# A change to a kernel

A Trainium2 kernel in raw Bass. Each change is traced through the code before it is run; then its result is given, and at the end why.

## The inputs

From the reference program:

~~~python
D_MODEL = 1024
BATCH = 1
SEQ = 512
DEPTH = 2
N_META = 16
CHUNK = 128
PAD = CHUNK - N_META
EPS = 1e-6
SSD_HEADS = 16
SSD_HEAD_DIM = 64
SSD_D_INNER = SSD_HEADS * SSD_HEAD_DIM
SSD_GROUPS = 2
SSD_HEADS_PER_GROUP = SSD_HEADS // SSD_GROUPS
SSD_STATE = 128
SSD_CONV = 4
SSD_CONV_CH = SSD_D_INNER + 2 * SSD_GROUPS * SSD_STATE
MLA_HEADS = 16
MLA_NOPE = 64
MLA_ROPE = 32
MLA_V = 64
MLA_Q_RANK = 384
MLA_KV_RANK = 256
ROPE_BASE = 10000.0
IN_SPLITS = (SSD_D_INNER, SSD_CONV_CH, SSD_HEADS, MLA_Q_RANK, MLA_KV_RANK, MLA_ROPE)
D_IN = sum(IN_SPLITS)
AB_WIDTH = SSD_D_INNER + MLA_HEADS * MLA_V
LRU_WIDTH = 1280
LRU_BLOCKS = 10
LRU_BLOCK = LRU_WIDTH // LRU_BLOCKS
LRU_CONV = 4
LRU_C = 8.0
D_FF = 4 * D_MODEL
N_EVEN = (DEPTH + 1) // 2
N_ODD = DEPTH // 2
kernel_name = 'hybrid_ssd_mla_rglru_sandwich_meta'
~~~

The reference program's inputs, by name, type and shape:

~~~text
x: float32 [1, 512, 1024]
meta_tokens: float32 [16, 1024]
mix_pre_g: float32 [2, 1024]
mix_post_g: float32 [2, 1024]
mlp_pre_g: float32 [2, 1024]
mlp_post_g: float32 [2, 1024]
w_up: float32 [2, 1024, 4096]
w_down: float32 [2, 4096, 1024]
w_in: float32 [1, 1024, 3248]
ssd_conv_w: float32 [1, 4, 1536]
ssd_conv_b: float32 [1, 1536]
ssd_dt_bias: float32 [1, 16]
ssd_a_log: float32 [1, 16]
ssd_d: float32 [1, 16]
ssd_norm_g: float32 [1, 1024]
mla_q_norm_g: float32 [1, 384]
mla_w_q_up: float32 [1, 384, 1536]
mla_kv_norm_g: float32 [1, 256]
mla_w_kv_up: float32 [1, 256, 2048]
w_out_ab: float32 [1, 2048, 1024]
rg_w_x: float32 [1, 1024, 1280]
rg_w_y: float32 [1, 1024, 1280]
rg_conv_w: float32 [1, 4, 1280]
rg_conv_b: float32 [1, 1280]
rg_w_a: float32 [1, 10, 128, 128]
rg_b_a: float32 [1, 1280]
rg_w_i: float32 [1, 10, 128, 128]
rg_b_i: float32 [1, 1280]
rg_lambda: float32 [1, 1280]
rg_w_out: float32 [1, 1280, 1024]
~~~

## The kernel

This version passes the check below. Parts that the changes do not touch are left out, as marked.

~~~python
from contextlib import ExitStack
import concourse.bass as bass
from concourse import mybir
F32 = mybir.dt.float32
F32R = mybir.dt.float32r
ACT = mybir.ActivationFunctionType
ALU = mybir.AluOpType
AX = mybir.AxisListType
P = 128
D = 1024
KT = D // P
SEQ = 512
META = 16
T = META + SEQ
# ... lines 15 to 17 left out
INNER = 1024
XBC = 1536
DT_COL = INNER + XBC
CQ_COL = DT_COL + 16
CKV_COL = CQ_COL + 384
KR_COL = CKV_COL + 256
HEADS = 16
# ... lines 25 to 30 left out
PACK_A = {"mix_pre_g": (0, 16), "mix_post_g": (16, 16), "mlp_pre_g": (32, 16), "mlp_post_g": (48, 16),
          "ssd_conv_w": (64, 48), "ssd_conv_b": (112, 12)}
PACK_B = {"ssd_norm_g": (0, 8), "mla_q_norm_g": (8, 3), "mla_kv_norm_g": (11, 2), "rg_conv_w": (13, 40),
          "rg_conv_b": (53, 10), "rg_b_a": (63, 10), "rg_b_i": (73, 10), "rg_lambda": (83, 10)}
ROWS_A, ROWS_B = 124, 93
CONSTS = 4 + 1 + len(PACK_A) + len(PACK_B) + 3
# ... lines 37 to 43 stand in the diff
for _n, _k, _, _ in STREAM:
    FIRST[_n] = _b
    _b += _k
BLOCKS = _b
_of = [row for row in STREAM for _ in range(row[1])]
def landed(b):
    return 16 * sum(_of[i][2] for i in range(b % 2, b + 1, 2))
# ... lines 51 to 63 stand in the diff
def build(nc, A, out):
    with ExitStack() as ctx:
        def sem(name):
            return ctx.enter_context(nc.semaphore(name))
        TB = 4 * T
        base = (nc.sbuf_base + 31) // 32 * 32
        def at(name, tile, shape, dt=F32, extra=0):
            return nc.alloc_sbuf_tensor_at(name, shape, dt, offset=base + tile * TB + extra)
        H = at("h_res", 0, [P, KT, T])
        RAW = at("w_raw", 8, [P, 2, 2048])
# ... lines 74 to 76 left out
        RS = at("rstd", Z0, [P, T])
        SQA = at("sq_sum", Z0 + 1, [P, T])
        SQT = at("sq_tmp", Z0 + 2, [P, 2, T])
        TMP = at("tmp", Z0 + 4, [P, 2, T])
        U0 = Z0 + 6
        UHI = at("u_hi", U0, [P, 16, T], F32R)
        ULO = at("u_lo", U0 + 16, [P, 16, T], F32R)
# ... lines 84 to 87 left out
        M = at("mix_out", M0, [P, KT, T])
# ... lines 89 to 93 left out
        CS = at("rope_cs", C0 + 1, [P, T])
        VA = at("vec_a", C0 + 2, [P, ROWS_A])
        VB = at("vec_b", C0 + 2, [P, ROWS_B], F32, 512)
        heads_in = at("heads_in", C0 + 2, [P, 2, HEADS], F32, 1024)
        expA = at("exp_a", C0 + 2, [P, HEADS], F32, 1152)
        dskip = at("d_skip", C0 + 2, [P, KT], F32, 1216)
        dtb = at("dt_bias", C0 + 2, [HEADS, 1], F32, 1248)
        cl = at("lru_c", C0 + 2, [P, LT], F32, 1280)
        eps = at("eps", C0 + 2, [P, 1], F32, 1600)
        LAM = at("lam_work", C0 + 2, [P, 4, LT], F32, 1440)
        assert base + (C0 + 4) * TB <= nc.sbuf_usable_end, (base, C0)
        XN = at("x_rows", U0, [P, 4, D])
        MN = at("meta_rows", U0 + 8, [META, D])
        PKA = at("pack_a", U0 + 10, [ROWS_A, P])
        PKB = at("pack_b", U0 + 10, [ROWS_B, P], F32, 512)
        C5 = at("latent_raw", U0, [P, 5, T])
        MISC = at("misc", U0 + 5, [P, T])
        CACC = at("conv_acc", U0 + 6, [P, 2, T])
# ... lines 112 to 117 stand in the diff
        DTC = at("dt_work", U0, [HEADS, 4, T])
        YT = at("ssd_y", U0 + 1, [P, KT, P])
        XS = at("ssd_chunk", U0 + 3, [P, 12, P])
        DTT = at("ssd_dt", U0 + 6, [P, 5, HEADS])
        DA = at("ssd_da", U0 + 6, [P, 5, HEADS], F32, 320)
        DTE = at("ssd_to_end", U0 + 6, [P, HEADS], F32, 640)
        CD = at("ssd_chunk_decay", U0 + 6, [P, HEADS], F32, 704)
        ACS = at("ssd_acs", U0 + 6, [P, HEADS], F32, 768)
        DAC = at("ssd_da_chunk", U0 + 6, [P, HEADS], F32, 832)
        MT = at("ssd_mt", U0 + 28, [P, HEADS, P])
        E = at("ssd_decay", A0, [P, HEADS, P])
        ER = at("ssd_exp", A0 + 4, [P, HEADS, P])
        HST = at("ssd_state", A0 + 8, [P, HEADS, VD])
        XDT = at("ssd_xdt", A0 + 10, [P, HEADS, VD])
        XDE = at("ssd_xde", A0 + 12, [P, HEADS, VD])
# ... lines 133 to 161 left out
        def sg(name):
            if name not in made:
                made[name] = ctx.enter_context(nc.semaphore(name))
            return made[name]
        def step(name, what):
            return sg(("pre_" if name.startswith("prep") else "norm_") + what)
        def g_tile(q, w, rows=slice(0, P)):
            return PS[rows, 2 * q:2 * q + 2, 0:w // 2]
        def two(ap):
            if len(ap.shape) == 3:
                return ap.rearrange("p o (h t) -> p (o h) t", h=2)
            return ap.rearrange("p (h t) -> p h t", h=2)
        def vec(name, j):
            if name in PACK_A:
                return VA[:, bass.ds(PACK_A[name][0] + j, 1)]
            return VB[:, bass.ds(PACK_B[name][0] + j, 1)]
# ... lines 178 to 203 left out
        def _(sp):
            for c in range(4):
                sp.dma_start(XN[:, c, :], A["x"][0, P * c:P * (c + 1), :]).then_inc(sg("x_landed"), 16)
            def wait_slot(b):
                sp.wait_ge(sg("w_hi_made"), b - 1)
                sp.wait_ge(sg("w_lo_made"), b - 1)
            def put(s, src, k=KT):
                m = src.shape[1]
# ... lines 212 to 238 stand in the diff
                landed_s = sg(f"w_landed_{s}")
                q = RAW[:, s, 0:768].rearrange("p (k h c) -> p k h c", k=3, h=2)
                kv = RAW[:, s, 768:1280].rearrange("p (v k h c) -> p v k h c", v=2, k=2, h=2)
                hs = bass.ds(pair * 2, 2)
                for k in range(3):
                    sp.dma_start(q[:, k, :, 0:96], wq[:, k, hs, :]).then_inc(landed_s, 16)
                    sp.dma_start(q[:, k, :, 96:112], wq[:, k, hs, 80:96]).then_inc(landed_s, 16)
                    sp.dma_start(q[:, k, :, 112:128], wq[:, k, hs, 64:80]).then_inc(landed_s, 16)
                for k in range(2):
                    for v in range(2):
                        sp.dma_start(kv[:, v, k], wkv[:, k, hs, VD * v:VD * (v + 1)]).then_inc(landed_s, 16)
            b0 = FIRST["att"]
            with sp.Fori(0, 4) as i:
                for s in range(2):
                    wait_slot(i * 2 + b0 + s)
                    put_heads((b0 + s) % 2, i * 2 + s)
            b0 = FIRST["wout"]
            with sp.Fori(0, 4) as i:
                for s in range(2):
                    wait_slot(i * 2 + b0 + s)
                    put((b0 + s) % 2, A["w_out_ab"][0, D * s:D * (s + 1), bass.ds(i * 256, 256)])
            def mlp(layer):
                b0 = FIRST[f"mlp{layer}"]
                for f in range(2):
                    with sp.Fori(0, 4) as i:
                        for s in range(2):
                            wait_slot(i * 2 + b0 + 16 * f + s)
                            put((b0 + s) % 2, A["w_up"][layer, :, bass.ds(i * 512 + DFF // 2 * f + 256 * s, 256)])
                    with sp.Fori(0, 4) as i:
                        for s in range(2):
                            wait_slot(i * 2 + b0 + 16 * f + 8 + s)
# ... lines 270 to 276 left out
            b0 = FIRST["lru"]
            names = ("rg_w_x", "rg_w_y")
            for s in range(2):
                wait_slot(b0 + s)
                put((b0 + s) % 2, A[names[s]][0, :, 0:256])
            sp.wait_ge(sg("fuse_term"), 2 * KT)
            for s in range(2):
                put_gates(s, s)
            with sp.Fori(1, LT // 2) as i:
                for s in range(2):
                    wait_slot(i * 2 + b0 + s)
                    put((b0 + s) % 2, A[names[s]][0, :, bass.ds(i * 256, 256)])
                for s in range(2):
                    sp.wait_ge(sg("gw_hi_made"), i * 2 + s - 1)
                    sp.wait_ge(sg("gw_lo_made"), i * 2 + s - 1)
                    put_gates(s, i * 2 + s)
            b0 = FIRST["rgo"]
            with sp.Fori(0, 4) as i:
                for s in range(2):
                    wait_slot(i * 2 + b0 + s)
                    put((b0 + s) % 2, A["rg_w_out"][0, :, bass.ds(i * 256 + P * s, P)], k=LT)
            mlp(1)
            for c in range(4):
                sp.wait_ge(sg("out_rows_act"), c + 1)
                sp.wait_ge(sg("out_rows_dve"), c + 1)
                sp.dma_start(out[0, P * c:P * (c + 1), :], OUTN[:, c, :]).then_inc(sg("out_stored"), 16)
            sp.wait_ge(sg("out_stored"), 64)
# ... lines 304 to 309 stand in the diff
            def sums(first, n, c0):
                with pool.Fori(0, n // 2) as i:
                    for s in range(2):
                        pool.wait_ge(sg("m_squared"), i * 2 + first + s + 1)
                        pool.wait_ge(sg("m_summed"), i * 2 + first + s + 2)
                        pool.tensor_tensor(SQA[:, c0:T], SQA[:, c0:T], SQT[:, s, c0:T], ALU.add
                                           ).then_inc(sg("m_summed"), 1)
            def residual(u, c0):
                for k in range(KT):
                    pool.wait_ge(sg("fuse_term"), KT * u + k + 1)
                    pool.tensor_tensor(H[:, k, c0:T], H[:, k, c0:T], TMP[:, k % 2, c0:T], ALU.add
# ... lines 321 to 324 left out
            def squares_up(first, c0):
                with pool.Fori(0, 8) as i:
                    for s in range(2):
                        pool.wait_ge(sg("g_evac"), i * 2 + first + s + 3)
                        pool.tensor_tensor(SQT[:, s, c0:T], TMP[:, s, c0:T], TMP[:, s, c0:T], ALU.mult
                                           ).then_inc(sg("up_square"), 1)
            def ssd(c, it=None):
# ... lines 332 to 338 left out
                if c > 0:
                    pool.wait_ge(sg("ssd_cd"), v)
                    pool.wait_ge(sg("ssd_y_mm"), v)
                    pool.tensor_tensor(HST[:, :, :], HST[:, :, :], CD[:, :].unsqueeze(2).to_broadcast([P, HEADS, VD]),
                                       ALU.mult).then_inc(sg("ssd_state_decayed"), 1)
                pool.wait_ge(sg("ssd_y_out"), v)
                z = Z[:, :, bass.ds(t0, L)]
                pool.tensor_tensor(z, z, YT[:, :, 0:L], ALU.mult).then_inc(sg("ssd_y_done"), 1)
            pool.wait_ge(sg("sqa_zero"), 1)
            pool.memset(XRAW[:, :, 0:3], 0.0).then_inc(sg("halo_ready"), 1)
            pool.wait_ge(sg("d_skip_ready"), 2)
            pool.wait_ge(sg("z_ready"), 8)
# ... lines 351 to 355 left out
            pool.wait_ge(step("yn", "ss"), 5 + KT)
# ... lines 357 to 373 left out
            def lru_input_gated(j):
                for s in range(2):
                    pool.wait_ge(sg("lru_i"), j * 2 + (s + 2))
                    pool.tensor_tensor(IG[:, s, :], IG[:, s, :], LACC[:, s, :], ALU.mult).then_inc(sg("lru_ix"), 1)
# ... lines 378 to 389 left out
        def _(act):
            landed_c = sg("consts_landed")
            for name, dst in (("c_ident", ident), ("c_neg", neg), ("c_triu", triu), ("c_cs", CS)):
                act.dma_start(dst[:, :], A[name]).then_inc(landed_c, 16)
            act.dma_start(MN[:, :], A["meta_tokens"]).then_inc(landed_c, 16)
            for pack, dst in ((PACK_A, PKA), (PACK_B, PKB)):
                for name, (row, n) in pack.items():
                    src = A[name]
                    src = src.rearrange("a b c -> (a b c)") if len(src.shape) == 3 else src.rearrange("a b -> (a b)")
                    act.dma_start(dst[row:row + n, :], src.rearrange("(n p) -> n p", p=P)).then_inc(landed_c, 16)
            act.dma_start(heads_in[:, 0, :], A["ssd_a_log"].to_broadcast([P, HEADS])).then_inc(landed_c, 16)
            act.dma_start(heads_in[:, 1, :], A["ssd_d"].to_broadcast([P, HEADS])).then_inc(landed_c, 16)
            act.dma_start(dtb[:, :], A["ssd_dt_bias"].rearrange("a b -> b a"), allow_slow_non_contiguous=True
                          ).then_inc(landed_c, 16)
            def split(b, i=0, turns=1):
                at_b = placed(b, i, turns)
                if at_b:
                    s, n, landed_at, free_at = at_b
                    act.wait_ge(sg(f"w_landed_{s}"), landed_at)
                    act.wait_ge(sg("w_used"), free_at)
                    act.activation(WHI[:, s, 0:n], RAW[:, s, 0:n], ACT.Copy).then_inc(sg("w_hi_made"), 1)
            for tau in range(5):
                t0, L = CHUNKS[tau]
                act.wait_ge(sg("x_turned"), 2 * tau + 1)
# ... lines 414 to 419 stand in the diff
                for k in range(KT):
                    if after:
                        act.wait_ge(sg("fuse_h"), t - KT + k + 1)
                    act.activation(AHI[:, k, c0:T], H[:, k, c0:T], ACT.Identity, scale=vec(name, KT * layer + k)
                                   ).then_inc(step(name_u, "hi"), 1)
# ... lines 425 to 428 left out
                act.activation(two(RS[:, c0:T]), g_tile(2, T - c0), ACT.Sqrt, scale=1.0 / D, bias=eps[:, :]).then_inc(step(name_u, "root"), 1)
            act.wait_ge(sg("vecs_ready"), 2)
            act.wait_ge(sg("x_in_act"), 5)
            act.wait_ge(sg("x_in_dve"), 5)
            act.wait_ge(sg("ones_ready"), 2)
# ... lines 434 to 479 stand in the diff
                act.wait_ge(sg(f"{name}_step"), 2)
                act.activation(x[:, 2, :], x[:, 1, :], ACT.Exp).then_inc(sg(f"{name}_act"), 1)
# ... lines 482 to 487 stand in the diff
                t0, L, v = chunk(c, it)
                act.wait_ge(sg("ssd_r_mm"), v)
                if c > 0:
                    act.wait_ge(sg("ssd_y_mm"), v - 1)
# ... lines 492 to 502 left out
                if ahead:
# ... lines 504 to 506 left out
                    stage(META if c == 0 else it * P + (META + P), P)
            act.wait_ge(sg("xbc_ready"), 12)
            act.wait_ge(sg("k_rope"), 1)
            act.wait_ge(sg("dt_turned"), 1)
            stage(0, META)
            ssd(0)
            with act.Fori(0, 3) as it:
# ... lines 514 to 520 stand in the diff
                        act.copy(KB[rows, s, h, :], KRS[64:96, :]).then_inc(sg("k_rope_placed"), 1)
            act.activation(ident_r[:, :], ident[:, :], ACT.Copy).then_inc(sg("mask_r"), 1)
            act.activation(neg_r[:, :], neg[:, :], ACT.Copy).then_inc(sg("mask_r"), 1)
            def keys_out(i, s):
                act.wait_ge(sg("tile_done"), i * 6 + (3 * s + DONE["att"] + 3))
                act.copy(two(KB[0:64, s, 0, :]), g_tile(3, T, slice(0, 64))).then_inc(sg("k_first"), 1)
                act.copy(two(KB[0:64, s, 1, :]), g_tile(3, T, slice(64, 128))).then_inc(sg("k_ready"), 1)
            def values_out(i, s):
                act.wait_ge(sg("w_used"), i * 2 + (s + FIRST["att"] + 3))
# ... lines 530 to 533 left out
            def att_high(i, s):
                act.wait_ge(sg("o_mm"), i * 20 + (10 * s + 10))
                act.activation(UHI[:, bass.ds(i * 2 + (s + KT), 1), META:T], PS[:, 4 + s:5 + s, :], ACT.Copy
# ... lines 537 to 566 left out
            def square(t, m, s, c0, i):
                act.wait_ge(sg("g_evac"), i * 2 + t + s + 3)
# ... lines 569 to 584 left out
            def post_root(u, c0):
                act.wait_ge(sg("fuse_ss"), u + 1)
                act.activation(two(RP[:, c0:T]), g_tile(2, T - c0), ACT.Sqrt, scale=1.0 / D, bias=eps[:, :]).then_inc(sg("fuse_root"), 1)
            def mlp(layer, c0):
                b0, t0 = FIRST[f"mlp{layer}"], G_FIRST[f"mlp{layer}"]
                for f in range(2):
                    with act.Fori(0, 4) as i:
                        for s in range(2):
                            for q in range(2):
                                n = i * 4 + 2 * s + q
                                act.wait_ge(sg("g_evac"), n + t0 + 24 * f + 3)
# ... lines 596 to 618 left out
            def lru_tap3(i, s):
                if not isinstance(i, int) or i > 0:
                    act.wait_ge(sg("lru_ix"), i * 2 + (s - 1))
                act.wait_ge(sg("g_evac"), i * 4 + s + t_lru + 3)
                act.activation(LACC[:, s, :], LRAW[:, s, 3:T + 3], ACT.Identity, scale=vec("rg_conv_w", i * 2 + s + 30),
                               bias=vec("rg_conv_b", i * 2 + s)).then_inc(sg("lconv_tap3"), 1)
# ... lines 625 to 627 left out
            def lru_gates(i):
                for s in range(2):
# ... lines 630 to 633 left out
                    act.activation(two(IG[:, s, :]), g_tile(3, T), ACT.Sigmoid, bias=vec("rg_b_i", n)).then_inc(sg("lru_i"), 1)
# ... lines 635 to 644 left out
            def lru_roots(j):
                for s in range(2):
                    act.wait_ge(sg("lru_q"), j * 2 + (s + 1))
                    act.activation(TH[:, s, :], TH[:, s, :], ACT.Sqrt, scale=-1.0).then_inc(sg("lru_root"), 1)
            def lru_gelu(j):
                for s in range(2):
                    act.wait_ge(sg("g_evac"), j * 4 + (s + 2 + t_lru + 3))
# ... lines 652 to 696 left out
        def _(pe):
            pe.sem_inc(sg("w_used"), 2)
            pe.wait_ge(sg("consts_landed"), 16 * CONSTS)
            for tau in range(5):
# ... lines 701 to 703 left out
                for j in range(2):
                    if tau >= 2:
                        pe.wait_ge(sg("x_in_dve" if j else "x_in_act"), tau - 1)
                    for k in range(4):
                        cols = slice(P * (4 * j + k), P * (4 * j + k + 1))
                        src = XN[:, tau - 1, cols] if tau else MN[:, cols]
# ... lines 710 to 714 left out
            def sum_squares(name, n, c0=0):
                w = (T - c0) // 2
                t, _ = BEFORE[name]
                for k in range(n):
                    pe.wait_ge(step(name, "sq"), t + k + 1)
                    for h in range(2):
                        mm = pe.matmul(PS[:, 4 + h, 0:w], ones[:, :], SQT[:, k % 2, c0 + h * w:c0 + (h + 1) * w],
                                       start=(k == 0), stop=(k == n - 1))
                    mm.then_inc(step(name, "ss"), 1)
            def product(q, ks, weight, x, c0=0, first=True, last=True, banks=None):
                w = (T - c0) // 2
                for k in ks:
                    (whi, wlo), (xhi, xlo) = weight(k), x(k)
                    for p, (a, b) in enumerate(((whi, xhi), (whi, xlo), (wlo, xhi))):
# ... lines 729 to 736 left out
            def weights(s, m, width=256, ks=KT, base=0):
                def get(k):
                    c = base + k % ks * width + m * P
                    return WHI[:, s, c:c + P], WLO[:, s, c:c + P]
                return get
# ... lines 742 to 751 stand in the diff
                w = (T - c0) // 2
                before, _ = BEFORE[name]
                take(b)
                pe.wait_ge(sg("g_evac"), t + 2)
                if before:
                    pe.wait_ge(sg("fuse_root"), BEFORE[name][1])
                for k in range(KT):
# ... lines 759 to 763 left out
                    pe.wait_ge(step(name, "lo"), before + k + 1)
                    for q in range(2):
                        mm = product(q, [k], weights(b % 2, q), normed, c0, first=(k == 0), last=(k == KT - 1))
                        if k == KT - 1:
# ... lines 768 to 781 stand in the diff
                t0, L = CHUNKS[tau]
                mm = pe.transpose(PS[0:L, 7, HEADS * tau:HEADS * (tau + 1)], DTC[:, 0, t0:t0 + L],
                                  ident[0:HEADS, 0:HEADS])
            mm.then_inc(sg("dt_turned"), 1)
            def decay_sums(c, it, v_before):
# ... lines 787 to 790 left out
                for h in range(HEADS):
# ... lines 792 to 841 left out
            pe.wait_ge(step("kvn", "lo"), 5)
# ... lines 843 to 958 left out
            def down(b, t, c0, i, ready=None):
                for s in range(2):
# ... lines 961 to 964 left out
                    for q in range(2):
                        if s == 0:
                            pe.wait_ge(sg("g_evac"), i * 2 + t + q + 1)
# ... lines 968 to 979 left out
            def mlp(layer, c0):
                b0, t0 = FIRST[f"mlp{layer}"], G_FIRST[f"mlp{layer}"]
# ... lines 982 to 993 left out
            down(FIRST["wout"], G_FIRST["wout"], 0, 0, lambda: (pe.wait_ge(sg("att_lo"), 8), pe.wait_ge(sg("meta_lo"), 8)))
# ... lines 995 to 999 left out
            b0, t0 = FIRST["lru"], G_FIRST["lru"]
            def lru_turn(i):
                if isinstance(i, int):
                    first_block("prep2", b0, t0)
                    pe.wait_ge(step("prep2", "root"), 3)
# ... lines 1005 to 1007 left out
                for s in range(2):
                    pe.wait_ge(sg("g_evac"), i * 4 + t0 + 2 + s + 1)
# ... lines 1010 to 1026 left out
            for ks in (range(LT - 2), range(LT - 2, LT)):
                for s in range(2):
                    if ks[0] == 0:
                        take(b + s)
                        pe.wait_ge(sg("g_evac"), t + s + 1)
# ... lines 1032 to 1037 left out
            with pe.Fori(1, 4) as i:
                for s in range(2):
                    take(b + s, i)
                    pe.wait_ge(sg("g_evac"), i * 2 + t + s + 1)
# ... lines 1042 to 1058 left out
        def _(dve):
            dve.sem_inc(sg("g_evac"), 2)
            def split(b, i=0, turns=1):
                at_b = placed(b, i, turns)
                if at_b:
                    s, n, _, free_at = at_b
                    dve.wait_ge(sg("w_hi_made"), free_at)
                    dve.tensor_tensor(WLO[:, s, 0:n], RAW[:, s, 0:n], WHI[:, s, 0:n].bitcast(F32), ALU.subtract
                                      ).then_inc(sg("w_lo_made"), 1)
# ... lines 1068 to 1084 left out
            def rstd(name, dst, c0=0):
                root, n = (step(name, "root"), BEFORE[name][1] + 1) if name in BEFORE else (sg("fuse_root"), int(name[4:]) + 1)
                dve.wait_ge(root, n)
                dve.reciprocal(dst[:, c0:T], dst[:, c0:T]).then_inc(sg("rstd_made"), 1)
                rstd.made += 1
                dve.wait_ge(sg("rstd_made"), rstd.made)
            rstd.made = 0
            def low_part(u, k, name, layer, c0):
                dve.wait_ge(step(f"prep{u}", "hi"), KT * u + k + 1)
                dve.scalar_tensor_tensor(out=ALO[:, k, c0:T], in0=H[:, k, c0:T], scalar=vec(name, KT * layer + k),
                                         in1=AHI[:, k, c0:T].bitcast(F32), op0=ALU.mult, op1=ALU.subtract
                                         ).then_inc(step(f"prep{u}", "lo"), 1)
# ... lines 1097 to 1099 left out
            rstd("prep0", RS)
            def tile_out(dst, q, c0=0, rows=slice(0, P)):
                return dve.tensor_tensor(two(dst), g_tile(q, T - c0, rows), two(RS[rows, c0:T]), ALU.mult)
            def done(stage, q, block_no, i, per_i, tiles_i):
                if q == 0:
                    dve.wait_ge(sg("tile_done"), i * tiles_i + DONE[stage] + block_no + 1)
                else:
                    dve.wait_ge(sg("w_used"), i * per_i + FIRST[stage] + block_no + 3)
            def taps(x, acc, weight, m, names, n, own):
                dve.wait_ge(sg(names[3]), n)
                dve.wait_ge(sg("g_evac"), own)
                for j in range(3):
                    dve.scalar_tensor_tensor(out=acc, in0=x[:, j:T + j], scalar=vec(weight, m(j)), in1=acc,
                                             op0=ALU.mult, op1=ALU.add).then_inc(sg(names[j]), 1)
                    if j < 2:
# ... lines 1115 to 1165 stand in the diff
                first().then_inc(step, 1)
                dve.wait_ge(step, 1)
                dve.scalar_tensor_tensor(out=x1, in0=x0, scalar=-1.0, in1=x0, op0=ALU.mult, op1=ALU.min
                                         ).then_inc(step, 1)
                dve.wait_ge(done_act, 1)
                dve.tensor_scalar(x1, e, 1.0, None, ALU.add).then_inc(step, 1)
                dve.wait_ge(done_act, 2)
                dve.wait_ge(step, 3)
                dve.tensor_scalar(x1, x1, -1.0, 1e-30, ALU.add, ALU.max).then_inc(step, 1)
                dve.wait_ge(step, 4)
                dve.reciprocal(x1, x1).then_inc(step, 1)
                dve.tensor_tensor(ln, ln, e, ALU.mult).then_inc(step, 1)
                dve.wait_ge(step, 6)
                dve.tensor_tensor(ln, ln, x1, ALU.mult).then_inc(step, 1)
                dve.wait_ge(step, 7)
                dve.tensor_scalar(x1, e, -0.5, 1.0, ALU.mult, ALU.add).then_inc(step, 1)
                dve.wait_ge(step, 8)
                dve.tensor_tensor(x1, x1, e, ALU.mult).then_inc(step, 1)
                dve.wait_ge(step, 9)
                dve.tensor_tensor(ln, ln, x1, ALU.max).then_inc(step, 1)
                dve.wait_ge(step, 10)
# ... lines 1187 to 1193 stand in the diff
            dve.tensor_copy(DTT[0:META, 0, :], turned[0:META, 0, :]).then_inc(sg("dt_rows"), 1)
            dve.tensor_copy(DTT[:, 1:5, :], turned[:, 1:5, :]).then_inc(sg("dt_rows"), 1)
            dve.wait_ge(sg("dt_rows"), 2)
            dve.scalar_tensor_tensor(out=DA[0:META, 0, :], in0=DTT[0:META, 0, :], scalar=-1.0, in1=expA[0:META, :],
                                     op0=ALU.mult, op1=ALU.mult).then_inc(sg("da_rows"), 1)
            dve.scalar_tensor_tensor(out=DA[:, 1:5, :], in0=DTT[:, 1:5, :], scalar=-1.0,
                                     in1=expA[:, :].unsqueeze(1).to_broadcast([P, 4, HEADS]),
                                     op0=ALU.mult, op1=ALU.mult).then_inc(sg("da_rows"), 1)
# ... lines 1202 to 1207 left out
            def ssd(c, it=None, ahead=True):
                t0, L, v = chunk(c, it)
                tau = slice(0, 1) if c == 0 else bass.ds(it + 1, 1)
                rows = slice(0, L)
                dve.wait_ge(sg("ssd_cb_mm"), v)
                dve.tensor_copy(ACS[rows, :], PS[rows, 6, 0:HEADS]).then_inc(sg("ssd_acs"), 1)
                dve.tensor_tensor(CBM[rows, :, 0:L],
                                  PS[rows, 6, P:3 * P].rearrange("p (g l) -> p g l", g=2)[:, :, 0:L],
                                  triu[rows, 0:L].unsqueeze(1).to_broadcast([L, 2, L]), ALU.mult).then_inc(sg("ssd_cb"), 1)
# ... lines 1217 to 1237 left out
                dve.tensor_tensor(XDT[rows, :, :].rearrange("p (b h) d -> p b h d", b=2), heads_of(PS[rows, 4:6, :]),
                                  dtt.unsqueeze(3).to_broadcast([L, 2, 8, VD]), ALU.mult).then_inc(sg("ssd_xdt"), 1)
# ... lines 1240 to 1247 left out
                dve.tensor_tensor(XDE[rows, :, :], XDT[rows, :, :], DTE[rows, :].unsqueeze(2).to_broadcast([L, HEADS, VD]),
                                  ALU.mult).then_inc(sg("ssd_xde"), 1)
# ... lines 1250 to 1252 left out
                dve.tensor_tensor(yt, PS[:, 6:8, :].rearrange("p b (j l) -> p b j l", j=4)[:, :, :, 0:L], yt, ALU.add
# ... lines 1254 to 1258 left out
                else:
                    dve.wait_ge(sg("ssd_state_decayed"), v - 1)
                    dve.tensor_tensor(hst, heads_of(PS[:, 4:6, :]), hst, ALU.add).then_inc(sg("ssd_state"), 1)
            stage_decay(0, slice(0, 1))
            ssd(0)
            with dve.Fori(0, 3) as it:
                ssd(1, it)
# ... lines 1266 to 1272 stand in the diff
                                         op0=ALU.mult, op1=ALU.mult).then_inc(sg("q_ready"), 1)
            def turn_out(before):
                _, n, u = before
                _, L, _ = unit(n)
# ... lines 1277 to 1282 left out
            def normalise(i, s, n):
# ... lines 1284 to 1288 left out
                dve.tensor_scalar(PR[0:L, n % 2, 0:w], PR[0:L, n % 2, 0:w], SUM[0:L, n % 2, :], None, ALU.mult
# ... lines 1290 to 1332 left out
            def out_tile(m, q, c0, add):
                dst, src = two(M[:, bass.ds(m, 1), c0:T]), g_tile(q, T - c0)
# ... lines 1335 to 1337 left out
            def outputs(stage, b, td, c0, uniform, add=False):
                n = 4 if uniform else 3
                def turn(i):
                    split(b + 2, i, n)
                    dve.wait_ge(sg("tile_done"), i + DONE[stage] + td + 1)
                    out_tile(i * 2, 0, c0, add).then_inc(sg("g_evac"), 1)
                    dve.wait_ge(sg("w_used"), i * 2 + b + 2 + 2)
                    out_tile(i * 2 + 1, 1, c0, add).then_inc(sg("g_evac"), 1)
# ... lines 1346 to 1350 left out
            def fuse(u, post, pre, layer, pre_layer, t_end, c0):
                rstd(f"fuse{u}", RP, c0)
                dve.wait_ge(sg("g_evac"), t_end + 2)
                for k in range(KT + 1):
                    if k < KT:
                        if k >= 2:
                            dve.wait_ge(sg("fuse_h"), KT * u + k - 1)
                        dve.scalar_tensor_tensor(out=TMP[:, k % 2, c0:T], in0=M[:, k, c0:T],
                                                 scalar=vec(post, KT * layer + k), in1=RP[:, c0:T],
                                                 op0=ALU.mult, op1=ALU.mult).then_inc(sg("fuse_term"), 1)
# ... lines 1361 to 1364 left out
            def mlp(layer, c0):
                b0, first = FIRST[f"mlp{layer}"], 32 * layer
                stage = f"mlp{layer}"
                for f in range(2):
                    with dve.Fori(0, 4) as i:
                        for s in range(2):
                            for q in range(2):
                                n = i * 4 + 2 * s + q
                                if q == 0:
                                    dve.wait_ge(sg("tile_done"), i * 2 + DONE[stage] + 12 * f + s + 1)
                                else:
                                    dve.wait_ge(sg("w_used"), i * 2 + b0 + 16 * f + s + 3)
                                dve.scalar_tensor_tensor(out=two(TMP[:, q, c0:T]), in0=g_tile(q, T - c0), scalar=0.0,
                                                         in1=two(RS[:, c0:T]), op0=ALU.max, op1=ALU.mult
                                                         ).then_inc(sg("g_evac"), 1)
# ... lines 1380 to 1385 left out
            def up_low(n, q, c0, first):
                dve.wait_ge(sg("up_square"), n + first + 1)
                dve.wait_ge(sg("up_hi"), n + first + 1)
                dve.tensor_tensor(ULO[:, bass.ds(n, 1), c0:T], SQT[:, q:q + 1, c0:T],
                                  UHI[:, bass.ds(n, 1), c0:T].bitcast(F32), ALU.subtract).then_inc(sg("up_lo"), 1)
# ... lines 1391 to 1396 left out
            dve.tensor_scalar(cl[:, :], LAM[:, 0, :], -8.0, None, ALU.mult).then_inc(sg("lru_c"), 1)
# ... lines 1398 to 1400 left out
            def lru_conv(i, s):
                if s == 0:
                    dve.wait_ge(sg("tile_done"), i * 2 + DONE["lru"] + 1)
                else:
                    dve.wait_ge(sg("w_used"), i * 2 + b_lru + 3)
                tile_out(LRAW[:, s, 3:T + 3], s).then_inc(sg("g_evac"), 1)
                taps(LRAW[:, s, :], LACC[:, s, :], "rg_conv_w", lambda j: i * 2 + (s + 10 * j), lnames, i * 2 + s + 1,
                     i * 4 + s + t_lru + 3)
            def lru_gate_out(i, s):
                if s == 0:
                    dve.wait_ge(sg("tile_done"), i * 2 + DONE["lru"] + 2)
                else:
                    dve.wait_ge(sg("w_used"), i * 2 + b_lru + 4)
                tile_out(GATE[:, bass.ds(i * 2 + s, 1), :], s).then_inc(sg("g_evac"), 1)
            def lru_expm1(j):
                for s in range(2):
                    dve.wait_ge(sg("lru_th"), j * 2 + (s + 1))
                    dve.wait_ge(sg("lru_a2"), j * 2 + (s + 1))
                    dve.scalar_tensor_tensor(out=TH[:, s, :], in0=A2[:, s, :], scalar=1.0, in1=TH[:, s, :],
                                             op0=ALU.add, op1=ALU.mult).then_inc(sg("lru_q"), 1)
# ... lines 1421 to 1467 left out
                    out_tile(i * 2 + s, s, META, False).then_inc(sg("g_evac"), 1)
# ... lines 1469 to 1502 left out
~~~

## The check

Each version is built for the chip and then run in the instruction-level simulator with its race detector on. The run must end, and the outputs must be finite and agree with the reference within bounds. A version can fail by a data race, a semaphore race, a deadlock, NaN or inf, wrong values, a read of memory that it has not written, or a refusal by the build. The simulator fills memory that was never written with NaN and refuses most reads of bytes that still belong to an earlier tile. The race detector takes semaphore waits and drains, with what follows from them, as order. Queue order serves between TensorE's matmuls and transposes, except in the row-tile case below; on another engine it does not order a compute instruction's write after an earlier compute instruction's read, whatever the distance. It also counts as data races, when nothing orders them, two engines on one PSUM bank and 32-partition quadrant, reads included; two matmuls from different row tiles of one tiling mode into one bank and quadrant; and two Pool instructions in which different Q7 cores both read or both write the same 16 partitions, the cores being counted from each operand's start partition. A wait on an engine's compute instruction covers its earlier compute instructions. Most reads of SBUF or PSUM bytes last written under another tensor's name are refused, padding included.

## Change 1, to the kernel above

~~~diff
--- before.py
+++ after.py
@@ -37,7 +37,7 @@
 BEFORE = {"qn": (0, 0), "kvn": (3, 1), "yn": (5, 2), "prep0": (0, 0), "prep1": (KT, 1), "prep2": (2 * KT, 2),
           "prep3": (3 * KT, 3)}
 DT_STEPS = 11
-STREAM = [("win", 10, 1, 2048), ("cq", 1, 1, 2048), ("misc", 1, 5, 2048), ("ckv", 1, 1, 2048),
+STREAM = [("cq", 1, 1, 2048), ("misc", 1, 5, 2048), ("ckv", 1, 1, 2048), ("win", 10, 1, 2048),
           ("att", 8, 13, 1280), ("wout", 8, 1, 2048), ("mlp0", 32, 1, 2048),
           ("lru", 10, 1, 2048), ("rgo", 8, 1, 1280), ("mlp1", 32, 1, 2048)]
 FIRST, _b = {}, 0
@@ -51,13 +51,13 @@
 def floats(b):
     return _of[b][3]
 G_FIRST, _t = {}, 0
-for _n, _k in [("win", 20), ("cq", 2), ("misc", 2), ("ckv", 2), ("wout", 8), ("mlp0", 48), ("lru", 20),
+for _n, _k in [("cq", 2), ("misc", 2), ("ckv", 2), ("win", 20), ("wout", 8), ("mlp0", 48), ("lru", 20),
                ("rgo", 8), ("mlp1", 48)]:
     G_FIRST[_n] = _t
     _t += _k
 DONE = {}
 _t = 0
-for _n, _k in [("win", 10), ("cq", 1), ("misc", 1), ("ckv", 1), ("att", 24), ("wout", 4), ("mlp0", 24),
+for _n, _k in [("cq", 1), ("misc", 1), ("ckv", 1), ("win", 10), ("att", 24), ("wout", 4), ("mlp0", 24),
                ("lru", 10), ("rgo", 0), ("mlp1", 24)]:
     DONE[_n] = _t
     _t += _k
@@ -112,6 +112,7 @@
         Z = at("z_gate", U0 + 8, [P, KT, T])
         XC = at("xbc_conv", U0 + 16, [P, 12, T])
         XRAW = at("conv_in", U0 + 28, [P, 2, T + 3])
+        RL = at("rstd_latent", U0 + 31, [P, T])
         LHI = at("latent_hi", M0, [P, 5, T], F32R)
         LLO = at("latent_lo", M0 + 5, [P, 5, T], F32R)
         KRS = at("k_rope", C0 + 3, [P, T])
@@ -212,27 +213,23 @@
                 sp.dma_start(RAW[:, s, 0:k * m].rearrange("p (k m) -> p k m", k=k),
                              src.rearrange("(k p) m -> p k m", p=P)).then_inc(sg(f"w_landed_{s}"), 16)
             w_in = A["w_in"][0]
-            for s in range(2):
-                put(s, w_in[:, INNER + 256 * s:INNER + 256 * (s + 1)])
-            with sp.Fori(1, 3) as i:
-                for s in range(2):
-                    wait_slot(i * 2 + s)
-                    put(s, w_in[:, bass.ds(i * 512 + INNER + 256 * s, 256)])
-            with sp.Fori(0, 2) as i:
-                for s in range(2):
-                    wait_slot(i * 2 + 6 + s)
-                    put(s, w_in[:, bass.ds(i * 512 + 256 * s, 256)])
-            wait_slot(FIRST["cq"])
-            put(FIRST["cq"] % 2, w_in[:, CQ_COL:CQ_COL + 256])
-            b = FIRST["misc"]
-            wait_slot(b)
-            slot = RAW[:, b % 2, :].rearrange("p (k m) -> p k m", k=KT)
+            put(0, w_in[:, CQ_COL:CQ_COL + 256])
+            slot = RAW[:, 1, :].rearrange("p (k m) -> p k m", k=KT)
             for dst, src, n in [(0, CQ_COL + 256, P), (P, DT_COL, HEADS), (P + 64, KR_COL, ROPE),
                                 (P + 96, KR_COL + ROPE // 2, ROPE // 2), (P + 112, KR_COL, ROPE // 2)]:
                 sp.dma_start(slot[:, :, dst:dst + n], w_in[:, src:src + n].rearrange("(k p) m -> p k m", p=P)
-                             ).then_inc(sg(f"w_landed_{b % 2}"), 16)
+                             ).then_inc(sg("w_landed_1"), 16)
             wait_slot(FIRST["ckv"])
-            put(FIRST["ckv"] % 2, w_in[:, CKV_COL:CKV_COL + 256])
+            put(0, w_in[:, CKV_COL:CKV_COL + 256])
+            b0 = FIRST["win"]
+            with sp.Fori(0, 3) as i:
+                for s in range(2):
+                    wait_slot(i * 2 + b0 + s)
+                    put((b0 + s) % 2, w_in[:, bass.ds(i * 512 + INNER + 256 * s, 256)])
+            with sp.Fori(0, 2) as i:
+                for s in range(2):
+                    wait_slot(i * 2 + b0 + 6 + s)
+                    put((b0 + s) % 2, w_in[:, bass.ds(i * 512 + 256 * s, 256)])
             wq = A["mla_w_q_up"][0].rearrange("(k p) (h c) -> p k h c", p=P, h=HEADS)
             wkv = A["mla_w_kv_up"][0].rearrange("(k p) (h c) -> p k h c", p=P, h=HEADS)
             def put_heads(s, pair):
@@ -304,6 +301,8 @@
         @block.gpsimd
         def _(pool):
             pool.memset(ones[:, :], 1.0).then_inc(sg("ones_ready"), 1)
+            gap = RAW[:, 1, :].rearrange("p (k m) -> p k m", k=KT)[:, :, P + HEADS:P + 64]
+            pool.memset(gap, 0.0).then_inc(sg("gap_zero"), 1)
             pool.memset(eps[:, :], EPS).then_inc(sg("ones_ready"), 1)
             pool.memset(SQA[:, :], 0.0).then_inc(sg("sqa_zero"), 1)
             pool.sem_inc(sg("m_summed"), 2)
@@ -414,6 +413,7 @@
                 act.copy(H[:, 0:4, t0:t0 + L], PS[:, 4 + 2 * tau % 4, :].rearrange("p (k t) -> p k t", k=4)[:, :, 0:L]
                          ).then_inc(sg("x_in_act"), 1)
             split(0)
+            act.wait_ge(sg("gap_zero"), 1)
             split(1)
             def prep(u, name, layer, c0, after):
                 name_u, t = f"prep{u}", KT * u
@@ -434,46 +434,41 @@
             prep(0, "mix_pre_g", 0, 0, False)
             act.wait_ge(sg("halo_ready"), 1)
             def conv_tap3(m, q):
-                act.wait_ge(sg("g_evac"), m + 3)
+                act.wait_ge(sg("g_evac"), m + G_FIRST["win"] + 3)
                 act.activation(CACC[:, q, :], XRAW[:, q, 3:T + 3], ACT.Identity, scale=vec("ssd_conv_w", m + 36),
                                bias=vec("ssd_conv_b", m)).then_inc(sg("conv_tap3"), 1)
             def conv_silu(m, q):
                 act.wait_ge(sg("conv_tap2"), m + 1)
                 act.activation(XC[:, bass.ds(m, 1), :], CACC[:, q:q + 1, :], ACT.Silu).then_inc(sg("xbc_ready"), 1)
-            with act.Fori(0, 3) as i:
-                for s in range(2):
-                    m = i * 4 + 2 * s
-                    conv_tap3(m, 0)
-                    conv_silu(m, 0)
-                    conv_tap3(m + 1, 1)
-                    split(s + 2, i, 3)
-                    conv_silu(m + 1, 1)
-            with act.Fori(0, 2) as i:
-                for s in range(2):
-                    for q in range(2):
-                        act.wait_ge(sg("g_evac"), i * 4 + 2 * s + q + 12 + 3)
-                        zt = Z[:, bass.ds(i * 4 + 2 * s + q, 1), :]
-                        act.activation(zt, zt, ACT.Silu).then_inc(sg("z_ready"), 1)
-                        if q == 1:
-                            split(s + 8, i, 2)
-            for b in range(12, 15):
-                split(b)
-            def norm_split(name, src, n, width, dst):
+            def conv_block(i, s, turns=1):
+                m = i * 4 + 2 * s
+                conv_tap3(m, 0)
+                conv_silu(m, 0)
+                conv_tap3(m + 1, 1)
+                split(FIRST["win"] + 2 + s, i, turns)
+                conv_silu(m + 1, 1)
+            def norm_split(name, src, n, width, dst, rstd=RL):
                 t, _ = BEFORE[name]
                 for k in range(n):
                     if k >= 2:
                         act.wait_ge(step(name, "ss"), t + k - 1)
                     act.activation(SQT[:, k % 2, :], src(k), ACT.Square).then_inc(step(name, "sq"), 1)
                 act.wait_ge(step(name, "ss"), t + n)
-                act.activation(two(RS[:, :]), g_tile(2, T), ACT.Sqrt, scale=1.0 / width, bias=eps[:, :]).then_inc(step(name, "root"), 1)
+                act.activation(two(rstd[:, :]), g_tile(2, T), ACT.Sqrt, scale=1.0 / width, bias=eps[:, :]).then_inc(step(name, "root"), 1)
                 for k in range(n):
                     act.wait_ge(step(name, "full"), t + k + 1)
                     act.activation(dst(k), TMP[:, k % 2, :], ACT.Copy).then_inc(step(name, "hi"), 1)
-            act.wait_ge(sg("g_evac"), 26 + 2)
+            for b in (2, 3, 4):
+                split(b)
+            conv_block(0, 0)
             norm_split("qn", lambda k: C5[:, k, :], 3, QRANK, lambda k: LHI[:, k, :])
+            conv_block(0, 1)
             norm_split("kvn", lambda k: C5[:, 3 + k, :], 2, KVRANK, lambda k: LHI[:, 3 + k, :])
             act.wait_ge(sg("k_rope_terms"), 1)
             act.copy(TMP[64:96, 1, :], TMP[96:128, 0, :]).then_inc(sg("k_rope_moved"), 1)
+            with act.Fori(1, 3) as i:
+                for s in range(2):
+                    conv_block(i, s, 3)
             act.wait_ge(landed_c, 16 * CONSTS)
             act.activation(expA[:, :], heads_in[:, 0, :], ACT.Exp).then_inc(sg("exp_a"), 1)
             def softplus_parts(name, x):
@@ -482,6 +477,11 @@
                 act.wait_ge(sg(f"{name}_step"), 3)
                 act.activation(x[:, 3, :], x[:, 1, :], ACT.Ln).then_inc(sg(f"{name}_act"), 1)
             softplus_parts("dt", DTC)
+            for n in range(8):
+                act.wait_ge(sg("g_evac"), G_FIRST["win"] + 12 + n + 3)
+                act.activation(Z[:, n, :], Z[:, n, :], ACT.Silu).then_inc(sg("z_ready"), 1)
+                if n % 2:
+                    split(FIRST["win"] + 8 + n // 2)
             def stage(t0, L):
                 act.copy(XS[:, :, 0:L], XC[:, :, bass.ds(t0, L)]).then_inc(sg("ssd_staged"), 1)
             def ssd(c, it=None, ahead=True):
@@ -514,7 +514,7 @@
                 ssd(1, it)
             ssd(1, 3, ahead=False)
             act.wait_ge(sg("ssd_y_done"), 5)
-            norm_split("yn", lambda k: Z[:, k, :], KT, INNER, lambda k: UHI[:, k, :])
+            norm_split("yn", lambda k: Z[:, k, :], KT, INNER, lambda k: UHI[:, k, :], RS)
             for s in range(2):
                 for h in range(2):
                     for rows in (slice(64, 96), slice(96, 128)):
@@ -742,10 +742,12 @@
             def stream_of(hi, lo, base=0):
                 return lambda k: (hi[:, base + k, :], lo[:, base + k, :])
             normed = stream_of(AHI, ALO)
-            def two_tiles(b, t, i=0, c0=0, per=4):
+            def two_tiles(b, t, i=0, c0=0, per=4, between=None):
                 take(b, i)
                 pe.wait_ge(sg("g_evac"), i * per + t + 1)
                 product(0, range(KT), weights(b % 2, 0), normed, c0).then_inc(sg("tile_done"), 1)
+                if between:
+                    between()
                 pe.wait_ge(sg("g_evac"), i * per + t + 2)
                 product(1, range(KT), weights(b % 2, 1), normed, c0).then_inc(sg("w_used"), 1)
             def first_block(name, b, t, c0=0):
@@ -768,14 +770,18 @@
                             mm.then_inc(sg("w_used" if q else "tile_done"), 1)
             first_block("prep0", 0, 0)
             two_tiles(1, 2)
-            with pe.Fori(1, 5) as i:
-                for s in range(2):
-                    two_tiles(s, 2 * s, i)
-            for name in ("cq", "misc", "ckv"):
-                two_tiles(FIRST[name], G_FIRST[name])
-            sum_squares("qn", 3)
-            pe.wait_ge(step("qn", "root"), 1)
-            sum_squares("kvn", 2)
+            two_tiles(2, 4)
+            b, t = FIRST["win"], G_FIRST["win"]
+            two_tiles(b, t)
+            two_tiles(b + 1, t + 2, between=lambda: sum_squares("qn", 3))
+            def sum_kv():
+                pe.wait_ge(step("qn", "root"), 1)
+                sum_squares("kvn", 2)
+            two_tiles(b + 2, t + 4, between=sum_kv)
+            two_tiles(b + 3, t + 6)
+            with pe.Fori(2, 5) as i:
+                for s in range(2):
+                    two_tiles(b + s, t + 2 * s, i)
             pe.wait_ge(sg("dt_step"), DT_STEPS)
             pe.wait_ge(step("kvn", "root"), 2)
             for tau in range(5):
@@ -1115,51 +1121,19 @@
                         dve.wait_ge(sg(names[j]), n)
             dve.wait_ge(sg("halo_ready"), 1)
             names = ["conv_tap0", "conv_tap1", "conv_tap2", "conv_tap3"]
-            with dve.Fori(0, 3) as i:
-                for s in range(2):
-                    for q in range(2):
-                        m = i * 4 + 2 * s + q
-                        done("win", q, s, i, 2, 2)
-                        tile_out(XRAW[:, q, 3:T + 3], q).then_inc(sg("g_evac"), 1)
-                        if q == 1:
-                            split(s + 2, i, 3)
-                        taps(XRAW[:, q, :], CACC[:, q, :], "ssd_conv_w", lambda j: m + 12 * j, names, m + 1, m + 3)
-            with dve.Fori(0, 2) as i:
-                for s in range(2):
-                    for q in range(2):
-                        done("win", q, 6 + s, i, 2, 2)
-                        tile_out(Z[:, bass.ds(i * 4 + 2 * s + q, 1), :], q).then_inc(sg("g_evac"), 1)
-                        if q == 1:
-                            split(s + 8, i, 2)
-            outs = [C5[:, 0, :], C5[:, 1, :], C5[:, 2, :], MISC[:, :], C5[:, 3, :], C5[:, 4, :]]
-            for n, stage in enumerate(("cq", "misc", "ckv")):
-                for q in range(2):
-                    done(stage, q, 0, 0, 0, 0)
-                    tile_out(outs[2 * n + q], q).then_inc(sg("g_evac"), 1)
-                    if q == 1:
-                        split(12 + n)
-            def norm_split(name, src, g, n, hi, lo):
-                rstd(name, RS)
+            def norm_split(name, src, g, n, hi, lo, mean_root=RL):
+                rstd(name, mean_root)
                 t, _ = BEFORE[name]
                 for k in range(n + 1):
                     if k < n:
                         if k >= 2:
                             dve.wait_ge(step(name, "lo"), t + k - 1)
-                        dve.scalar_tensor_tensor(out=TMP[:, k % 2, :], in0=src(k), scalar=vec(g, k), in1=RS[:, :],
+                        dve.scalar_tensor_tensor(out=TMP[:, k % 2, :], in0=src(k), scalar=vec(g, k), in1=mean_root[:, :],
                                                  op0=ALU.mult, op1=ALU.mult).then_inc(step(name, "full"), 1)
                     if k:
                         dve.wait_ge(step(name, "hi"), t + k)
                         dve.tensor_tensor(lo(k - 1), TMP[:, (k - 1) % 2, :], hi(k - 1).bitcast(F32), ALU.subtract
                                           ).then_inc(step(name, "lo"), 1)
-            dve.wait_ge(sg("g_evac"), 28)
-            norm_split("qn", lambda k: C5[:, k, :], "mla_q_norm_g", 3,
-                       lambda k: LHI[:, k, :], lambda k: LLO[:, k, :])
-            norm_split("kvn", lambda k: C5[:, 3 + k, :], "mla_kv_norm_g", 2,
-                       lambda k: LHI[:, 3 + k, :], lambda k: LLO[:, 3 + k, :])
-            dve.wait_ge(step("kvn", "lo"), 5)
-            dve.tensor_tensor(TMP[64:128, 0, :], MISC[64:128, :], CS[64:128, :], ALU.mult).then_inc(sg("k_rope_terms"), 1)
-            dve.wait_ge(sg("k_rope_moved"), 1)
-            dve.tensor_tensor(KRS[64:96, :], TMP[64:96, 0, :], TMP[64:96, 1, :], ALU.add).then_inc(sg("k_rope"), 1)
             def softplus(name, x, first):
                 step, done_act = sg(f"{name}_step"), sg(f"{name}_act")
                 x0, x1, e, ln = (x[:, j, :] for j in range(4))
@@ -1187,7 +1161,40 @@
                 dve.scalar_tensor_tensor(out=x0, in0=x0, scalar=0.0, in1=ln, op0=ALU.max, op1=ALU.add
                                          ).then_inc(step, 1)
                 dve.wait_ge(step, DT_STEPS)
+            outs = [C5[:, 0, :], C5[:, 1, :], C5[:, 2, :], MISC[:, :], C5[:, 3, :], C5[:, 4, :]]
+            for n, stage in enumerate(("cq", "misc", "ckv")):
+                for q in range(2):
+                    done(stage, q, 0, 0, 0, 0)
+                    tile_out(outs[2 * n + q], q).then_inc(sg("g_evac"), 1)
+                split(2 + n)
+            def conv_block(i, s, turns=1):
+                for q in range(2):
+                    m = i * 4 + 2 * s + q
+                    done("win", q, s, i, 2, 2)
+                    tile_out(XRAW[:, q, 3:T + 3], q).then_inc(sg("g_evac"), 1)
+                    if q == 1:
+                        split(FIRST["win"] + 2 + s, i, turns)
+                    taps(XRAW[:, q, :], CACC[:, q, :], "ssd_conv_w", lambda j: m + 12 * j, names, m + 1,
+                         m + G_FIRST["win"] + 3)
+            conv_block(0, 0)
+            norm_split("qn", lambda k: C5[:, k, :], "mla_q_norm_g", 3,
+                       lambda k: LHI[:, k, :], lambda k: LLO[:, k, :])
+            conv_block(0, 1)
+            norm_split("kvn", lambda k: C5[:, 3 + k, :], "mla_kv_norm_g", 2,
+                       lambda k: LHI[:, 3 + k, :], lambda k: LLO[:, 3 + k, :])
+            dve.wait_ge(step("kvn", "lo"), 5)
+            dve.tensor_tensor(TMP[64:128, 0, :], MISC[64:128, :], CS[64:128, :], ALU.mult).then_inc(sg("k_rope_terms"), 1)
+            dve.wait_ge(sg("k_rope_moved"), 1)
+            dve.tensor_tensor(KRS[64:96, :], TMP[64:96, 0, :], TMP[64:96, 1, :], ALU.add).then_inc(sg("k_rope"), 1)
+            with dve.Fori(1, 3) as i:
+                for s in range(2):
+                    conv_block(i, s, 3)
             softplus("dt", DTC, lambda: dve.tensor_scalar(DTC[:, 0, :], MISC[0:HEADS, :], dtb[:, :], None, ALU.add))
+            for n in range(8):
+                done("win", n % 2, 6 + n // 2, 0, 0, 0)
+                tile_out(Z[:, n, :], n % 2).then_inc(sg("g_evac"), 1)
+                if n % 2:
+                    split(FIRST["win"] + 8 + n // 2)
             dve.wait_ge(sg("dt_turned"), 1)
             dve.wait_ge(sg("exp_a"), 1)
             turned = PS[:, 7, 0:5 * HEADS].rearrange("p (c h) -> p c h", c=5)
@@ -1266,7 +1273,7 @@
             ssd(1, 3, ahead=False)
             dve.wait_ge(sg("ssd_y_done"), 5)
             norm_split("yn", lambda k: Z[:, k, :], "ssd_norm_g", KT,
-                       lambda k: UHI[:, k, :], lambda k: ULO[:, k, :])
+                       lambda k: UHI[:, k, :], lambda k: ULO[:, k, :], RS)
             def queries_out(i, s, h):
                 dve.wait_ge(sg("tile_done"), i * 6 + (3 * s + DONE["att"] + h + 1))
                 dve.scalar_tensor_tensor(out=two(QB[:, s, h, :]), in0=g_tile(3, T), scalar=SCALE, in1=two(CS[:, :]),
~~~

### Trace

1. Hunks in the diff's order.
   - `STREAM`, `G_FIRST`, `DONE`: cq, misc, ckv move ahead of win.
   - `RL`: new [P,T] tile at `U0 + 31`.
   - SP: load order, columns and `wait_slot` values.
   - Pool: `gap` memset into `RAW` slot 1, semaphore `gap_zero`.
   - ACT: a `gap_zero` wait before `split(1)`; `conv_block`; `norm_split` with `RL`; Z silu after softplus; yn keeps `RS`.
   - PE: `between` callbacks, sums inside blocks 4 and 5, `Fori(2, 5)`.
   - DVE: latent tiles first, conv blocks interleaved with norms, then softplus, then Z.

2. Numbering. Blocks become cq 0, misc 1, ckv 2, win 3 to 12, att still 13. `G_FIRST` is 0, 2, 4, 6 with wout still 26. `DONE` is 0, 1, 2, 3 with att still 13. Later stages keep their constants.

3. SP. `wait_slot(b)` asks for b-1 splits of each kind, meaning block b-2 is split. Block 2 waits for 1. The win loop i=0, s=0 waits on block 3 and uses slot 1; i=2, s=1 is block 8, columns 1024+1024+256. The Z loop covers blocks 9 to 12, columns 0 to 1023. Slot 1's first load is misc with five DMAs, so `landed(1)` is 80 and block 3 gives 96. Block 3's DMA is issued only after split 1, whose ACT instruction waited for its landed count, so increments of the two do not mix.

4. Does slot 1 hold unwritten bytes? Each group of 256 columns receives 0:128, 128:144, 192:224, 224:240 and 240:256. The gap is 144:192, exactly `P + HEADS:P + 64`. Formerly older win data filled it. Now Pool writes it under the name `w_raw`, disjoint from the DMAs, and `act.wait_ge(sg("gap_zero"), 1)` stands before `split(1)`. The DVE split waits on `w_hi_made`, so it is covered too. Block 3's overwrite waits for both splits. `ones_ready` still counts 2.

5. Space and aliases of `RL`. TB is 2112 bytes. `XRAW` takes 2*531*4 = 4248 bytes from tile 28, ending 24 bytes into tile 30. `RL` is tile 31, inside the 32 tiles of UHI/ULO. `MT` (8192 bytes from tile 28) overlaps it, but belongs to the SSD stage, after `k_rope` and so after the last `RL` read. ACT's Sqrt writes all T columns of `RL` before DVE's reciprocal.

6. Split sequence. ACT: 0, 1, then 2, 3, 4; `conv_block(0,0)` gives 5; `(0,1)` gives 6; the loop with base 5+s, i=1,2 gives 7, 8, 9, 10; Z gives 11, 12, 13, 14. DVE makes the same list. The body of `placed` is left out; blocks 5, 7, 9 and 6, 8, 10 are all one-DMA win blocks, so its turns are uniform.

7. Counts. Tile n is evacuated when `g_evac` is n+3. `conv_tap3(m)` waits m+9, tile 6+m: right. Z: 21+n, tile 18+n: right. `done("win", q, s, i, 2, 2)`: `tile_done` 2i+s+4 and `w_used` 2i+s+6, block 3+2i+s: right. PE at i=2, s=0: block 7, tile 14, waits 8+6+1=15, so tile 12 is out. Last trip i=4, s=1: block 12, tile 30-6=24, waits 16+8+1=25. Here 4i+t+2s is 16+6+2=24 and tile 24 needs n+1=25: right.

8. Correction of wording in step 7: that tile number is read directly as 24; the subtraction is not needed. Weight slot is `b % 2` with b already 3+s, and 2i keeps parity.

9. Deadlock at the start? ACT split 2 needs block 0, split 3 block 1, split 4 block 2. PE block 2 needs tiles 2 and 3 evacuated. DVE evacuates misc before `split(3)`, and its wait for split 2 needs only block 0. Closed. In `conv_block(0,0)` DVE issues tile 7 before waiting on hi split 5; ACT reaches that after `conv_tap3(1)`, needing tile 7. Closed.

10. Deadlock at the norms? PE block 4 runs product 0 after tile 6 is out, then `sum_squares("qn", 3)`. Its squares follow ACT's `conv_block(0,0)`, which needs block 3 only. DVE's qn waits for the root, then goes to `conv_block(0,1)`, whose q=0 tile was already done. Block 5 needs tile 8, given there, and split 5. `sum_kv` waits on squares after ACT's `conv_block(0,1)`, needing block 4 only. Block 6 needs tile 10, given by DVE after kvn; kvn needs only the sum in block 5, earlier on PE. Softplus needs no PE result beyond MISC. Block 10 needs tile 18, after softplus. No cycle.

11. Removed `g_evac` 28 waits: who orders the reads of `C5`? ACT passed `conv_tap3(1)`, waiting 10, which covers tiles 0 to 7, hence all of C5 and MISC. DVE passed `taps` with own value 9 and 10. The Trainium skill warns that a same-engine read-after-write on VectorE needs a semaphore; these waits supply it.

12. Does any norm now destroy live data? Win tile-outs keep reading `RS`; qn and kvn write `RL`. ACT's kvn Sqrt follows qn's third `full`, so DVE's reads of `RL` are finished. yn writes `RS` after `ssd_y_done`. `LHI`/`LLO` at `M0` are now written while PE still reads `AHI`/`ALO`. Do they overlap? Those definitions are left out. SSD buffers at `A0` run to A0+14, and the fuse reads `M` at `M0` while prep writes AHI, so M0 appears separate; no printed line shows an overlap.

13. `TMP`, `SQT`, `CACC`. TMP[0] is rewritten by kvn after `rstd_made`, a wait covering the last DVE read; ACT reads are covered by `hi`. SQT for kvn follows `ss` 3. Silu reads CACC before tap3 rewrites it: DVE's next `taps` waits `conv_tap3` issued after the silu, and the later `g_evac` carries this back to ACT. `DTC` covers C5 only after `lo` 5 and `hi`. `DTT` over CACC follows `dt_act`, after all silus.

14. PSUM. The Trainium skill names collisions by bank and quadrant. Sums use banks 4 and 5, products 0 to 3. Prep0's root read of 4 and 5 is complete before any `g_evac` PE has waited for; kvn sums wait on root 1; bank 7 is used after. The `start` on banks 4 and 5 leaves the product groups' bits alone.

15. Weighing. No fault was found. The riskiest new access is the split of misc from a slot with no older data, closed by the `gap_zero` wait. Next is the latent read without the old wait, closed by `conv_tap3(1)`'s count of 10. The unseen placement of AHI/ALO against M0 leaves some risk. The forecast is a pass.

Verdict before the run: it passes the check (chance of passing: 85 in 100).

### Result

The version passed the check.

## Why change 1 passed

A near version read memory that it had not written, or went out of bounds:

~~~text
RuntimeError: Attempt to read data for sbuf tensor w_raw_50 (id: 7) accessed memory that's partially uninitialized
~~~

From that version to this one:

~~~diff
--- before.py
+++ after.py
@@ -302,4 +302,6 @@
         def _(pool):
             pool.memset(ones[:, :], 1.0).then_inc(sg("ones_ready"), 1)
+            gap = RAW[:, 1, :].rearrange("p (k m) -> p k m", k=KT)[:, :, P + HEADS:P + 64]
+            pool.memset(gap, 0.0).then_inc(sg("gap_zero"), 1)
             pool.memset(eps[:, :], EPS).then_inc(sg("ones_ready"), 1)
             pool.memset(SQA[:, :], 0.0).then_inc(sg("sqa_zero"), 1)
@@ -412,4 +414,5 @@
                          ).then_inc(sg("x_in_act"), 1)
             split(0)
+            act.wait_ge(sg("gap_zero"), 1)
             split(1)
             def prep(u, name, layer, c0, after):
~~~

The move makes misc the first block in weight slot 1. Its five DMAs fill columns 0:144 and 192:256 of each 256-column group, so 144:192 is never loaded. `split` nevertheless copies the whole slot through `RAW[:, s, 0:n]`.

In the passing kernel misc was block 11, also in slot 1, so the gap still held bytes of an earlier win block under the same name. Here `pool.memset(gap, 0.0)` writes exactly `P + HEADS:P + 64`, and `act.wait_ge(sg("gap_zero"), 1)` stands before `split(1)`. The low split is covered through `w_hi_made`, and block 3 overwrites the slot only after both splits.

The near version lacks only the memset and its wait. Its message names `w_raw` as "partially uninitialized"; the reader is likely ACT's `split(1)`, since the message does not name the instruction. The deciding rule, that memory never written may as a rule not be read, comes from the check and the message.

The interleaving holds because each norm sum on PE needs only squares whose ACT predecessors wait for an earlier block. The latent norms use `RL`, so `RS` stays intact for the win tiles still to come out.

The trace in hindsight. The forecast was right; step 4 decided it, with the gap at 144:192, its writer and its wait.

Step 14 is false in "complete before any `g_evac` PE has waited for": `first_block` waits for 2, which `dve.sem_inc(sg("g_evac"), 2)` alone meets. The order comes from the wait for 9 before the qn sum, met only after tile 6 is out, hence after `rstd("prep0", RS)`.

Step 7's "tile 30-6=24" has no source; step 8 withdraws it and 16+6+2=24 stands.

Step 6 rested on the left-out `placed`, step 12 on the left-out placing of AHI and ALO, and step 5 on unseen writers of `MT`. The pass settles these for the simulator; a chip was not run.

To carry over. When blocks that share a buffer slot are reordered, check whether the new first user fills every byte that the full-width read takes, or only looked complete because an earlier block had filled its gap; then check that the fill is ordered before that read.
